# A change to a kernel

A Trainium2 kernel in raw Bass. Each change is traced through the code before it is run; then its result is given, and at the end why.

## The inputs

From the reference program:

~~~python
D_MODEL = 1024
BATCH = 1
SEQ = 512
DEPTH = 1
DEC_BATCH = 8
DEC_SEQ = 4
PAST_LEN = 1024
PAGE_SIZE = 128
HEAD_DIM = 64
CONV_CH = D_MODEL // 4
WINDOWS = (128, 512, 2048)
DILATIONS = (1, 4, 16)
N_DIL_GROUPS = len(WINDOWS)
HEADS_PER_GROUP = (D_MODEL - CONV_CH) // (N_DIL_GROUPS * HEAD_DIM)
N_ATTN_HEADS = N_DIL_GROUPS * HEADS_PER_GROUP
ATTN_WIDTH = N_ATTN_HEADS * HEAD_DIM
N_STEPS = WINDOWS[0] // DILATIONS[0]
N_KEYS = N_STEPS + 1
BLK = 128
CONV_K = 3
N_BUCKETS = 32
MAX_DISTANCE = WINDOWS[-1]
N_EXPERTS = 64
TOP_K = 8
N_ROUTE_GROUPS = 8
TOPK_GROUPS = 4
D_EXPERT = D_MODEL // 4
ROUTED_SCALE = 2.5
MOE_CHUNK = 512
RMS_EPS = 1e-6
N_PROJ = 3 * ATTN_WIDTH + 3 * CONV_CH
kernel_name = 'hymba_dilated_swa_shortconv_moe_step'
~~~

The reference program's inputs, by name, type and shape:

~~~text
x_prompt: float32 [1, 512, 1024]
x_sample: float32 [8, 4, 1024]
c_prompt: float32 [1, 1024]
c_sample: float32 [8, 1024]
cache_k_w128: float32 [1, 8, 128, 4, 64]
cache_v_w128: float32 [1, 8, 128, 4, 64]
cache_k_w512: float32 [1, 8, 512, 4, 64]
cache_v_w512: float32 [1, 8, 512, 4, 64]
cache_k_w2048: float32 [1, 8, 1024, 4, 64]
cache_v_w2048: float32 [1, 8, 1024, 4, 64]
state_conv: float32 [1, 8, 2, 256]
rel_bias: float32 [32, 12]
norm1_g: float32 [1, 1024]
norm2_g: float32 [1, 1024]
w_ada: float32 [1, 1024, 6144]
b_ada: float32 [1, 6144]
w_in: float32 [1, 1024, 3072]
q_norm_g: float32 [1, 64]
k_norm_g: float32 [1, 64]
conv_w: float32 [1, 3, 256]
w_o: float32 [1, 1024, 1024]
w_router: float32 [1, 1024, 64]
b_router: float32 [1, 64]
w_gate_e: float32 [1, 64, 1024, 256]
w_up_e: float32 [1, 64, 1024, 256]
w_down_e: float32 [1, 64, 256, 1024]
w_gate_s: float32 [1, 1024, 256]
w_up_s: float32 [1, 1024, 256]
w_down_s: float32 [1, 256, 1024]
~~~

## The kernel

This version passes the check below. Parts that the changes do not touch are left out, as marked.

~~~python
from contextlib import ExitStack
import numpy as np
import concourse.bass as bass
from concourse import mybir
F32 = mybir.dt.float32
BF16 = mybir.dt.bfloat16
I32 = mybir.dt.int32
ALU = mybir.AluOpType
ACT = mybir.ActivationFunctionType
AX = mybir.AxisListType.X
P = 128
D = 1024
KD = D // P
# ... lines 14 to 16 left out
B = 8
T = 4
NS = B * T
NTOK = SEQ + NS
TILES = 5
SAMPLE = 4
ORDER = [4, 0, 1, 2, 3]
# ... lines 24 to 27 left out
AW = G * GW
CC = 256
NE = 64
# ... lines 31 to 38 left out
ADA_W = 2048
ADA_R = SEC // ADA_W
ADA_C = ADA_W // 512
PJ_W = 384
WO_W = (384, 384, 256)
# ... lines 44 to 49 left out
KEYS = (128, 128, 64)
SEG = tuple(k + NS for k in KEYS)
SOFF = (0, SEG[0], SEG[0] + SEG[1])
SW = sum(SEG)
HROW = D + NE
# ... lines 55 to 167 left out
WIDE = [(g, b) for g in (1, 2) for b in range(B)]
VUNITS = [WIDE[0]]
for _k in range(B):
    VUNITS += [WIDE[_k + 1], (0, _k)]
VUNITS += WIDE[B + 1:]
# ... lines 173 to 177 left out
COPY_UNITS = (2, 5)
COPY_STEPS = range(4, 18, 2)
# ... lines 180 to 187 stand in the diff
    slots = [7, 3, 4, 5, 6, 8, 2, 1]
    chunks = NPROJ // PJ_W
    items += [("proj", 0)]
    slots += [0]
    for c in range(chunks):
        items += [("ada", KD + 2 * c), ("ada", KD + 2 * c + 1)]
        slots += [2, 9]
        if c + 1 < chunks:
# ... lines 196 to 202 stand in the diff
    k_prompt, v_prompt, k_sample, v_sample = (kp0, kp1, kp2), (vp0, vp1, vp2), (ks0, ks1, ks2), (vs0, vs1, vs2)
    k_cache = (a["cache_k_w128"], a["cache_k_w512"], a["cache_k_w2048"])
    v_cache = (a["cache_v_w128"], a["cache_v_w512"], a["cache_v_w2048"])
    mods_d = nc.dram_tensor("mods_d", [1 + B, SEC], F32, kind="Internal").ap()
    new_d = nc.dram_tensor("new_d", [3, NS, AW], F32, kind="Internal").ap()
    bias_d = nc.dram_tensor("bias_d", [G * H, NVEC * VL], F32, kind="Internal").ap()
    h2_d = nc.dram_tensor("h2_d", [TR, HROW], F32, kind="Internal").ap()
    y_d = nc.dram_tensor("y_d", [TR, D], F32, kind="Internal").ap()
    z_d = nc.dram_tensor("z_d", [TR, D], F32, kind="Internal").ap()
# ... lines 212 to 219 left out
    with ExitStack() as ctx:
# ... lines 221 to 241 left out
        m_vr = take(TILES * AW)
        m_kn = take(5 * PJ_W)
        m_mod = take(4 * D)
        m_smp = take(7 * D)
        m_att = take(3072)
# ... lines 247 to 253 stand in the diff
        qT, kT = at(m_qk, 6, NTOK), at(m_qk + 6 * NTOK, 6, NTOK)
        h2T = at(m_qk, KD, NTOK)
        hs = at(m_qk + KD * NTOK, 2, NTOK)
        v_r = at(m_vr, TILES, AW)
        kn = [at(m_kn + PJ_W * i, PJ_W) for i in range(3)]
        sq = [at(m_kn + PJ_W * (3 + i), PJ_W) for i in range(2)]
        wt = [at(m_kn + PJ_W * i, PJ_W) for i in range(2)]
        tb = [at(m_mod + NVEC * P * i, NVEC, P) for i in range(2)]
        vm = at(m_mod + 2 * NVEC * P, GW + B * 2 * T)
        headmask, fold = vm[:, 0:GW], vm[:, GW:].rearrange("p (b s t) -> p b s t", b=B, s=2)
        vmul = [at(m_mod + 2 * NVEC * P + GW + B * 2 * T + GW * i, GW) for i in range(2)]
        part = at(m_mod + 3200, PJ_W, parts=NS)
# ... lines 266 to 272 left out
        m2 = [[at(m_smp + D * (3 * s + i), D) for i in range(3)] for s in range(2)]
# ... lines 274 to 315 left out
        h2_row = [at(m_att + D * i, D) for i in range(2)]
        sg = at(m_cv, 2, NTOK)
        y_row = [at(m_cv + 2 * NTOK + D * i, D) for i in range(2)]
        RW = TILES * NE
        r_sc, r_sel, r_ma, r_mr, r_m, r_g, r_pos, r_t8, r_gt, r_eq = (at(m_vr + RW * i, RW) for i in range(10))
        m_r = m_vr + 10 * RW
        r_gs, r_rank, r_gmb = (at(m_r + 40 * i, 40) for i in range(3))
        r_den = at(m_r + 120, TILES)
# ... lines 324 to 327 left out
        r_mb = r_m.bitcast(BF16)[:, 0:RW]
        e_cmp, e_ge, e_late = r_mr[0:NE, 0:NE], r_sel[0:NE, 0:NE], r_ma
        pos = at(m_vr + 6 * RW, TILES, ROLES * ITERS)
        rT = at(m_vr + 8 * RW, TILES * P, parts=NE)
# ... lines 332 to 354 left out
        pb = [ctx.enter_context(nc.psum_tensor(f"pb{i}", [P, 512], F32)) for i in range(8)]
# ... lines 356 to 362 left out
        s_m1, s_m2, s_wr = sem("s_m1"), sem("s_m2"), sem("s_wr")
# ... lines 364 to 378 left out
        s_S, s_add, s_mx, s_ex, s_P, s_Tp, s_T, s_O, s_Oe = (sem(n) for n in (
            "s_S", "s_add", "s_mx", "s_ex", "s_P", "s_Tp", "s_T", "s_O", "s_Oe"))
        s_wo, s_wg, s_x1 = sem("s_wo"), sem("s_wg"), sem("s_x1")
        s_caches, s_newrows = sem("s_caches"), sem("s_newrows")
        s_vm, s_mask, s_fold = sem("s_vm"), sem("s_mask"), sem("s_fold")
        s_ss2, s_var2, s_sd2, s_h2, s_h2p, s_h2T = (sem(n) for n in (
# ... lines 385 to 387 left out
        s_lg, s_rz, s_sc, s_su, s_sg, s_hs, s_sd_, s_ysh, s_M, s_G, s_gw, s_rT, s_meta = (
            sem(n) for n in ("s_lg", "s_rz", "s_sc", "s_su", "s_sg", "s_hs", "s_sd_", "s_ysh", "s_M", "s_G", "s_gw",
                             "s_rT", "s_meta"))
        s_route, s_pick = sem("s_route"), sem("s_pick")
# ... lines 392 to 400 left out
        items, slots_of = ring_items()
# ... lines 402 to 405 left out
        for n, (kind, i) in enumerate(items):
# ... lines 407 to 417 left out
        def ring_uses(kind, i):
            return items.index((kind, i))
        def ada_after(c):
            return (1, 3) if c < 6 else (0, 1)
        def tok(j):
            return slice(P * j, P * j + (NS if j == SAMPLE else P))
        def nt(j):
            return NS if j == SAMPLE else P
# ... lines 426 to 434 left out
        def _(eng):
# ... lines 436 to 440 left out
            eng.dma_start(b_rows[:], b_ada).then_inc(s_in, 16)
            eng.dma_start(cst[:], a["k_cst"]).then_inc(s_cst, 16)
# ... lines 443 to 449 stand in the diff
                        eng.wait_ge(s_ada, i0 + 1)
# ... lines 451 to 457 stand in the diff
                        eng.wait_ge(s_cT, 1)
                    dst, src = slot[:, 0:ADA_W], w_ada[:, i % KD, ADA_W * (i // KD):ADA_W * (i // KD + 1)]
                elif kind == "proj":
                    dst = slot.rearrange("p (k n) -> p k n", k=KD)
                    src = w_in[:, :, PJ_W * i:PJ_W * (i + 1)]
                elif kind == "wo":
                    dst = slot[:, 0:KD * WO_W[i]].rearrange("p (k n) -> p k n", k=KD)
                    src = w_o[:, :, sum(WO_W[:i]):sum(WO_W[:i + 1])]
                elif kind == "sdown":
                    dst = slot[:, 0:2 * D].rearrange("p (k n) -> p k n", k=2)
                    src = a["w_down_s"].rearrange("z (k p) n -> p (z k) n", p=P)
                else:
# ... lines 470 to 476 stand in the diff
            for tt in range(TILES):
                eng.dma_start(h2_d[tok(tt), D:HROW], r_g[0:nt(tt), NE * tt:NE * (tt + 1)]).then_inc(s_gw, 16)
# ... lines 479 to 491 left out
            load_gu(1, first[1])
            load_dn(0, first[0])
# ... lines 494 to 501 stand in the diff
            eng.wait_ge(s_sd_, 2 * TILES)
            load_gu(3, first[3])
# ... lines 504 to 520 left out
            for tt in ORDER:
                eng.dma_start(yf[tt][0:nt(tt), :], y_d[tok(tt), :]).then_inc(s_yf[tt], 16)
                eng.dma_start(zf[tt][0:nt(tt), :], z_d[tok(tt), :]).then_inc(s_yf[tt], 16)
            for j, tt in enumerate(ORDER):
                eng.wait_ge(s_fin, j + 1)
                eng.dma_start(ys if tt == SAMPLE else yp[tt], yf[tt][0:nt(tt), :]).then_inc(s_yout, 16)
# ... lines 527 to 530 left out
        def _(eng):
# ... lines 532 to 537 left out
            eng.dma_start(gq[:], a["q_norm_g"].to_broadcast([P, DH])).then_inc(s_tables, 16)
            eng.dma_start(gk[:], a["k_norm_g"].to_broadcast([P, DH])).then_inc(s_tables, 16)
            eng.dma_start(br[:], a["b_router"].to_broadcast([P, NE])).then_inc(s_tables, 16)
            eng.wait_ge(s_bev, 5)
            eng.dma_start(bias_d, bv[:]).then_inc(s_bvw, 16)
            def mods_out(r):
                for c in range(ADA_C):
                    c0 = ADA_W * r + 512 * c
                    eng.dma_start(mods_d[:, c0:c0 + 512], msb[32 * c:32 * c + 1 + B, :]).then_inc(s_modw, 16)
# ... lines 547 to 594 left out
            eng.wait_ge(s_add, H)
# ... lines 596 to 598 left out
            eng.wait_ge(s_add, 2 * H)
# ... lines 600 to 691 left out
        def _(eng):
# ... lines 693 to 700 left out
            for q in range(9):
                c0 = 32 * (q % 4)
# ... lines 703 to 750 left out
            for c in range(8):
                for j, tt in enumerate(ORDER if c < 6 else range(3)):
                    n = nt(tt)
                    z = 5 * c + j if c < 6 else 30 + 3 * (c - 6) + j
                    whole = pb[z % 2][0:n, 0:PJ_W]
                    if z < 30 and tt == SAMPLE:
                        eng.wait_ge(s_part, c + 1)
                        whole = part
                    if z == 20:
                        eng.wait_ge(s_ada, 2 * KD)
                        eng.activation(msb[:], pb[5][:, :], ACT.Copy).then_inc(s_msb, 1)
                    if z < 20:
# ... lines 763 to 765 left out
                        eng.activation(sq[z % 2][0:n, :], whole, ACT.Square).then_inc(s_sq, 1)
                        eng.wait_ge(s_var, z + 1)
                        eng.activation(ssq[z % 2][0:n, :], ssq[z % 2][0:n, :], ACT.Sqrt).then_inc(s_sd, 1)
                    elif z < 30:
                        eng.wait_ge(s_pj, pj_done(z))
                        eng.activation(v_r[0:n, tt, PJ_W * (c - 4):PJ_W * (c - 3)], whole,
                                       ACT.Copy).then_inc(s_pjv, 1)
                    elif z < 34:
# ... lines 774 to 776 left out
                        eng.activation(dst[:, SEQ:NTOK], pb[2 + z % 2][:, 0:NS], ACT.Copy).then_inc(s_pjv, 1)
# ... lines 778 to 781 left out
                    if z in COPY_UNITS:
                        eng.dma_start(*copies[FIRST_COPIES + COPY_UNITS.index(z)]).then_inc(s_caches, 16)
# ... lines 784 to 789 left out
            eng.dma_start(new_d[2], v_r[0:NS, SAMPLE, :]).then_inc(s_vout, 16)
            copied = FIRST_COPIES + len(COPY_UNITS)
            eng.wait_ge(s_snew, 1)
            for o in range(2):
                eng.activation(stn[:].rearrange("p g (e o n) -> p o g e n", e=2, o=2)[:, o],
                               pb[6 + o][0:NS, 0:2 * NS * G].rearrange("p (g e n) -> p g e n", g=G, e=2),
                               ACT.Copy).then_inc(s_snT, 1)
            eng.wait_ge(s_snew, 2)
            eng.activation(cso[:], pb[5][0:18, 0:CC], ACT.Copy).then_inc(s_snT, 1)
# ... lines 799 to 803 left out
            for u in range(18):
                if u in COPY_STEPS:
                    eng.dma_start(*copies[copied + COPY_STEPS.index(u)]).then_inc(s_caches, 16)
# ... lines 807 to 811 left out
                if u >= 2:
# ... lines 813 to 815 left out
                    eng.activation(catT[hb:hb + DH, 0:6, P * r:P * (r + 1)].rearrange("p (g e) n -> p e g n", e=2)[:, h // 2],
                                   pb[6][hb:hb + DH, 0:G * P].rearrange("p (g n) -> p g n", g=G),
                                   ACT.Copy).then_inc(s_Oe, 1)
                if u == 1:
                    eng.wait_ge(s_sPTp, 1)
                    eng.activation(spT[:, 0:2, :], pb[7][:, 0:256].rearrange("p (a b) -> p a b", a=2), ACT.Copy)
                    eng.activation(spT[0:64, 2, :], pb[7][0:64, 256:384], ACT.Copy).then_inc(s_sPT, 1)
                if u == 2:
                    eng.wait_ge(s_sPTp, 2)
                    eng.activation(spT[0:NS, 3:6, :], pb[7][0:NS, 0:384].rearrange("p (a b) -> p a b", a=3),
                                   ACT.Copy).then_inc(s_sPT, 1)
                if 1 <= u <= 16:
# ... lines 828 to 833 left out
                    eng.activation(pT_t[i][:, 0:512], pb[4][:, :], ACT.Copy).then_inc(s_T, 1)
                    eng.wait_ge(s_Tp, 2 * u)
                    eng.activation(pT_t[i][:, 512:768], pb[5][:, 0:256], ACT.Copy).then_inc(s_T, 1)
            eng.wait_ge(s_fold, len(WIDE))
            for hh in range(2):
                o = pb[7][DH * hh:DH * (hh + 1), 0:384].rearrange("p (q s n) -> p s q n", q=6, s=2)[:, hh]
                eng.activation(catT[DH * hh:DH * (hh + 1), 0:6, SEQ:NTOK], o, ACT.Copy).then_inc(s_sO, 1)
# ... lines 841 to 843 left out
            for kv, dsts in ((1, k_sample), (2, v_sample)):
                for g in range(G):
                    eng.dma_start(dsts[g][0, :, WB[g] - T:, :, :].rearrange("b t h d -> b t (h d)"),
                                  new_d[kv].rearrange("(b t) n -> b t n", t=T)[:, :, GW * g:GW * (g + 1)]
# ... lines 848 to 885 stand in the diff
                for half in range(2):
                    u = 2 * j + half
                    eng.wait_ge(s_sd_, u + 1)
                    eng.activation(y_row[j % 2][0:nt(tt), 512 * half:512 * half + 512], pb[YB[u % 4]][0:nt(tt), :],
                                   ACT.Copy).then_inc(s_ysh, 1)
                eng.wait_ge(s_ysh, 2 * j + 2)
                eng.dma_start(y_d[tok(tt), :], y_row[j % 2][0:nt(tt), :]).then_inc(s_yw[j % 2], 16)
            def x_evac(t, i):
                eng.wait_ge(s_tp, 6 * i + 2 * t + 1)
                eng.activation(xT[t][:, 0:4, :], pb[4][:, :].rearrange("p (k n) -> p k n", k=4), ACT.Copy
# ... lines 896 to 903 left out
            with eng.Fori(0, groups) as i:
# ... lines 905 to 911 left out
                def y_evac(t):
                    eng.wait_ge(s_dn, 6 * i + 2 * t + 1)
                    eng.activation(yo[t][:, 0:512], pb[2][:, :], ACT.Copy).then_inc(s_ya, 1)
# ... lines 915 to 928 left out
        def _(eng):
            ident, flip = const("ident"), const("flip")
            def turn(dst, src, parts):
                return eng.transpose(dst, src, ident[0:parts, 0:parts])
# ... lines 933 to 936 left out
            for k in range(KD):
                last = turn(pb[6][:, 9 * k:9 * k + 9], csig[:, P * k:P * (k + 1)], 9)
            last.then_inc(s_cT, 1)
            turn(pb[6][:, 192:211], rows19[:, 0:P], 19)
            turn(pb[6][:, 211:230], rows19[:, P:CC], 19)
            turn(pb[6][:, 230:230 + KD], rows8[:, :], KD).then_inc(s_cT, 1)
# ... lines 943 to 957 left out
            for q in range(9):
                if q >= 4:
                    eng.wait_ge(s_bev, q - 3)
                c0 = 32 * (q % 4)
# ... lines 962 to 972 left out
            for g in range(G):
                for t in range(T):
                    c0 = SW * t + SOFF[g]
# ... lines 976 to 996 left out
            def quarters(bank, width, xT, w, done):
                for k in range(KD):
                    c0 = NS * (k % 4)
                    mm = eng.matmul(bank[c0:c0 + NS, 0:width], lhsT=xT[:, k, tok(SAMPLE)], rhs=w[:, k, :],
                                    start=(k < 4), stop=(k >= KD - 4))
                    if k >= KD - 4:
                        mm.then_inc(done, 1)
            def qk_turn(z):
# ... lines 1005 to 1009 left out
                for m in range(3):
                    to, rows = pb[2 + z % 2][:, n * m:n * (m + 1)], kn[z % 3][0:n, P * m:P * (m + 1)]
                    if z < 10 and tt != SAMPLE:
                        last = eng.matmul(to, lhsT=rows, rhs=flip, start=True, stop=True)
                    else:
                        last = turn(to, rows, n)
# ... lines 1016 to 1049 left out
            for h in (0, 2, 1, 3):
                for g in range(G):
                    hb, q = DH * (h % 2), 2 * g + h // 2
                    c0 = 2 * NS * g + NS * (h // 2)
# ... lines 1054 to 1062 left out
            for g in range(G):
                turn(pb[7][:, SOFF[g]:SOFF[g] + KEYS[g]], st[0:KEYS[g], g, :], KEYS[g])
                last = turn(pb[7][:, SOFF[g] + KEYS[g]:SOFF[g] + SEG[g]], stn[:, g, :], NS)
            last.then_inc(s_snew, 1)
# ... lines 1067 to 1079 left out
            def fold_values(m):
# ... lines 1081 to 1087 left out
                mm.then_inc(s_fold, 1)
            for u in range(18):
                if u >= 2:
                    eng.wait_ge(s_add, u - 1)
# ... lines 1092 to 1118 left out
                if u == 1:
                    eng.wait_ge(s_smx, 2)
                    for g in range(G):
                        last = turn(pb[7][0:KEYS[g], P * g:P * (g + 1)], sp[:, SOFF[g]:SOFF[g] + KEYS[g]], P)
                    last.then_inc(s_sPTp, 1)
                if u == 2:
                    eng.wait_ge(s_sPT, 1)
                    for g in range(G):
                        last = turn(pb[7][0:NS, P * g:P * (g + 1)], sp[:, SOFF[g] + KEYS[g]:SOFF[g] + SEG[g]], P)
                    last.then_inc(s_sPTp, 1)
# ... lines 1129 to 1158 left out
                            mm.then_inc(s_Tp, 1)
            fold_values(len(WIDE) - 1)
            eng.wait_ge(s_Oe, 16)
# ... lines 1162 to 1185 stand in the diff
                for k in range(KD):
# ... lines 1187 to 1203 stand in the diff
            eng.wait_ge(s_h2T, 2 * TILES)
            ring_in(n_g)
            ring_in(n_u)
            upper, ones = const("upper"), const("ones")
            def ranks():
                eng.wait_ge(s_M, 2)
                eng.wait_ge(s_hs, 1)
                for j in range(TILES):
                    eng.matmul(pb[3][0:NE, 0:NE], lhsT=onesb[:, 0:NE], rhs=r_mb[:, NE * j:NE * (j + 1)],
                               start=(j == 0), stop=(j == TILES - 1))
                for j in range(TILES):
                    mm = eng.matmul(pb[3][0:NE, NE:NE + 1], lhsT=r_mb[:, NE * j:NE * (j + 1)], rhs=onesb[:, 0:1],
                                    start=(j == 0), stop=(j == TILES - 1))
                mm.then_inc(s_route, 1)
                for k in range(TILES):
                    to = pb[k // 4][0:NE, P * (k % 4):P * (k % 4 + 1)]
                    for j in range(k + 1):
                        mm = eng.matmul(to, lhsT=r_mb[:, NE * j:NE * (j + 1)], rhs=upperb if j == k else onesb,
                                        start=(j == 0), stop=(j == k))
                mm.then_inc(s_route, 1)
            def served(lo, hi):
                at_ = NE if lo == 0 else 0
                eng.matmul(pb[3][at_:at_ + 1, P:P + NE], lhsT=const("iotacol", parts=NE), rhs=e_pick[:, lo:hi],
                           start=True, stop=True).then_inc(s_route, 1)
            def places():
                eng.wait_ge(s_rT, 1)
                for k in range(TILES):
                    to = pb[2][:, P * k:P * (k + 1)] if k < 4 else pb[6][:, 0:P]
                    eng.matmul(to, lhsT=rT[:, P * k:P * (k + 1)], rhs=e_pick, start=True, stop=False)
# ... lines 1233 to 1245 stand in the diff
                                   start=(k == 0), stop=(k == KD - 1))
                    for k in range(KD):
# ... lines 1248 to 1260 stand in the diff
                    eng.wait_ge(s_ysh, u - 3)
                for f in range(2):
                    mm = eng.matmul(pb[YB[u % 4]][0:nt(tt), :], lhsT=hs[:, f, tok(tt)], rhs=wd[:, f, 512 * half:512 * half + 512],
                                    start=(f == 0), stop=(f == 1))
                mm.then_inc(s_sd_, 1)
            def slots(i):
                eng.wait_ge(s_oneh, i + 1)
                for t in range(ET):
                    for k in range(TILES):
# ... lines 1270 to 1284 stand in the diff
            def x_turn(t, i):
                eng.wait_ge(s_ga[t], 16 * i + 16)
                for k in range(KD):
                    mm = turn(pb[4 + k // 4][:, P * (k % 4):P * (k % 4 + 1)], xg[t][:, P * k:P * (k + 1)], P)
# ... lines 1289 to 1353 left out
        def _(eng):
            links = [0]
            def link(ins):
                links[0] += 1
                ins.then_inc(s_link, 1)
                eng.wait_ge(s_link, links[0])
# ... lines 1360 to 1370 left out
            eng.tensor_tensor(ts[:], pb[7][:, 0:SW], const("smask"), ALU.add).then_inc(s_ts, 1)
            eng.wait_ge(s_ss1, TILES)
            eng.tensor_scalar(ss1, ss1, 1.0 / D, EPS, ALU.mult, ALU.add).then_inc(s_var1, 1)
            eng.wait_ge(s_sd1, 1)
            link(eng.reciprocal(rs1, rs1))
            for j, tt in enumerate(ORDER):
# ... lines 1377 to 1379 left out
                eng.tensor_scalar(xn[j % 2][0:n, :], x_t[0:n, tt, :], rs1[0:n, tt:tt + 1], None, ALU.mult).then_inc(s_h, 1)
            eng.wait_ge(s_hTp, 2 * TILES + 1)
            rows_of = pb[5][:, :].rearrange("p (j c r) -> p j c r", j=4, c=ADA_C)
            for a_ in range(2):
                ks = slice(4 * a_, 4 * a_ + 4)
                eng.tensor_copy(shT[:, ks, :], rows_of[:, :, a_, 0:1 + B])
                last = eng.scalar_tensor_tensor(out=scT[:, ks, :], in0=rows_of[:, :, 2 + a_, 0:1 + B], scalar=1.0,
# ... lines 1387 to 1413 left out
            def add_parts(bank, width):
                link(eng.tensor_copy(part[:, 0:width], bank[0:NS, 0:width]))
                for c0 in (NS, 2 * NS, 3 * NS):
                    last = eng.tensor_tensor(part[:, 0:width], bank[c0:c0 + NS, 0:width], part[:, 0:width], ALU.add)
                    if c0 < 3 * NS:
                        link(last)
                return last
            scored = 0
            for c in range(8):
                for j, tt in enumerate(ORDER if c < 6 else range(3)):
# ... lines 1424 to 1431 left out
                    if z < 20:
                        i = z % 2
                        whole = part if tt == SAMPLE else pb[i][0:n, 0:PJ_W]
# ... lines 1435 to 1502 left out
            eng.tensor_reduce(snm, sp[:], AX, ALU.max, negate=True).then_inc(s_smx, 1)
# ... lines 1504 to 1511 left out
            def mask(m):
                if m >= 2:
                    eng.wait_ge(s_fold, m - 1)
                eng.tensor_tensor(vmul[m % 2], pb[2 * (m % 2) + 1][:, GW:2 * GW], headmask, ALU.mult).then_inc(s_mask, 1)
            eng.wait_ge(s_vm, 16)
            for u in range(18):
                if u >= 2:
                    eng.wait_ge(s_spv, SPV[VUNITS.index(WIDE[u - 2])])
                if u < 16:
# ... lines 1521 to 1530 left out
                    eng.tensor_tensor(sc_t[i][:, 512:768].rearrange("p (a b) -> p a b", a=2),
                                      hi[:, 0:256].rearrange("p (a b) -> p a b", a=2), tab[:, 7:9, :], ALU.add
                                      ).then_inc(s_add, 1)
                if 1 <= u <= 16:
                    norm(u - 1)
                if u < 16:
                    eng.wait_ge(s_add, u + 1)
                    eng.tensor_reduce(nmx[:, i:i + 1], sc_t[i][:], AX, ALU.max, negate=True).then_inc(s_mx, 1)
# ... lines 1539 to 1542 left out
            def inverse_rms(j):
                tt = ORDER[j]
                n = nt(tt)
                eng.wait_ge(s_ss2, j + 1)
                eng.tensor_scalar(ss2[0:n, tt:tt + 1], ss2[0:n, tt:tt + 1], 1.0 / D, EPS, ALU.mult, ALU.add
                                  ).then_inc(s_var2, 1)
                eng.wait_ge(s_sd2, j + 1)
                link(eng.reciprocal(rs2[0:n, tt:tt + 1], rs2[0:n, tt:tt + 1]))
                if j == 0:
                    eng.wait_ge(s_m2, 16 * 2 * (T + 1))
            def second_norm(j):
                tt = ORDER[j]
                n, s = nt(tt), int(tt == SAMPLE)
                if j >= 2:
                    eng.wait_ge(s_h2p, 2 * j - 2)
                    eng.wait_ge(s_h2w[j % 2], 16 * (j // 2))
                row = chunked(h2_row[j % 2][0:n, :])
                link(eng.scalar_tensor_tensor(out=row, in0=strided(x_t[0:n, tt, :]), scalar=rs2[0:n, tt:tt + 1],
# ... lines 1561 to 1592 stand in the diff
                return v.rearrange("p (k n) -> p k n", k=TILES)
            link(eng.tensor_tensor(r3(r_sel), r3(r_sc), br[:].unsqueeze(1).to_broadcast([P, TILES, NE]), ALU.add))
            for q in range(TILES * 8):
                last = eng.max(r_t8[:, 8 * q:8 * q + 8], r_sel[:, 8 * q:8 * q + 8])
            link(last)
            t8 = r_t8.rearrange("p (q n) -> p q n", n=8)
            link(eng.tensor_tensor(r_gs, t8[:, :, 0], t8[:, :, 1], ALU.add))
            gs = r_gs.rearrange("p (k g) -> p k g", k=TILES)
            other = gs.unsqueeze(2).to_broadcast([P, TILES, 8, 8])
# ... lines 1602 to 1606 left out
            link(eng.tensor_tensor(r3(r_eq), r3(r_eq), const("tri8").unsqueeze(1).to_broadcast([P, TILES, 64]), ALU.mult))
            link(eng.tensor_tensor(r_gt, r_gt, r_eq, ALU.add))
            link(eng.tensor_reduce(r_rank, r_gt.rearrange("p (q n) -> p q n", n=8), AX, ALU.add))
            link(eng.tensor_scalar(r_gmb, r_rank, 3.5, NEG, ALU.is_ge, ALU.mult))
            link(eng.tensor_tensor(r_ma.rearrange("p (q n) -> p q n", n=8), r_sel.rearrange("p (q n) -> p q n", n=8),
                                   r_gmb.unsqueeze(2).to_broadcast([P, TILES * 8, 8]), ALU.add))
            for k in range(TILES):
                last = eng.max(r_top[:, k, :], r_ma[:, NE * k:NE * (k + 1)])
            link(last)
# ... lines 1616 to 1626 stand in the diff
                eng.tensor_tensor(hs[:, f, 0:SEQ], pb[4 * f + 1][:, :], sg[:, f, 0:SEQ], ALU.mult)
# ... lines 1628 to 1640 stand in the diff
                                     op1=ALU.subtract)
            link(eng.scalar_tensor_tensor(out=e_kcol, in0=pb[3][0:NE, NE:NE + 1], scalar=float(NE),
                                          in1=const("iotacol", parts=NE), op0=ALU.mult, op1=ALU.subtract))
            link(eng.tensor_scalar(e_cmp, e_key, e_kcol, None, ALU.is_gt))
            link(eng.tensor_reduce(e_rank, e_cmp, AX, ALU.add))
            eng.memset(e_from, 0.0)
            eng.tensor_scalar(e_pick[:, 0:NE], iota[:, 0:NE], e_rank, None, ALU.is_equal).then_inc(s_pick, 1)
# ... lines 1648 to 1652 left out
            eng.tensor_reduce(e_units, e_small[:, 0:8], AX, ALU.add).then_inc(s_pick, 1)
            eng.wait_ge(s_route, 3)
# ... lines 1655 to 1657 left out
            eng.wait_ge(s_route, 4)
            begin = pb[2][0:NE, 0:1]
            unit = const("unit", parts=NE)
            eng.wait_ge(s_pick, 2)
            eng.tensor_scalar(e_small[0:1, :], iota[0:1, 0:QUART], float(ROLES), pb[2][0:1, 1:2], ALU.mult, ALU.is_lt)
            eng.tensor_tensor(e_end, begin, e_units, ALU.add)
# ... lines 1664 to 1667 left out
                                          op1=ALU.mult))
            link(eng.tensor_scalar(e_from[:, NE:P], unit, -float(UNIT), e_base, ALU.mult, ALU.add))
            eng.tensor_tensor(e_from[:, NE:P], e_from[:, NE:P], e_pick[:, NE:P], ALU.mult).then_inc(s_pick, 1)
# ... lines 1671 to 1676 stand in the diff
            eng.wait_ge(s_route, 6)
            table = pos.rearrange("p k (c h n) -> p k c h n", c=ROLES, h=2)
            for k0, nk, bank in ((0, 4, pb[2][:, :]), (4, 1, pb[6][:, 0:P])):
                got = bank.rearrange("p (k h u) -> p k h u", k=nk, h=2)
                last = e_late.rearrange("p (k u) -> p k u", k=TILES)[:, k0:k0 + nk]
# ... lines 1682 to 1684 left out
                link(eng.tensor_scalar(last, got[:, :, 1, :], UNIT - FAR, 4.0 * FAR, ALU.is_ge, ALU.mult))
                link(eng.tensor_tensor(table[:, k0:k0 + nk, :, 1, :], by_role(got[:, :, 1, :]), by_role(last), ALU.add))
            def one_hot(i):
                for c, lo, n, p0 in PLACES:
                    at_ = bass.ds(ITERS * c + i, 1) if not isinstance(i, int) else slice(ITERS * c + i, ITERS * c + i + 1)
                    last = eng.tensor_tensor(oneh[:, :, lo:lo + n], pos[:, :, at_].to_broadcast([P, TILES, n]),
                                             const("place")[:, p0:p0 + n].unsqueeze(1).to_broadcast([P, TILES, n]),
                                             ALU.is_equal)
                last.then_inc(s_oneh, 1)
# ... lines 1694 to 1696 left out
            def rows(i):
# ... lines 1698 to 1702 left out
                eng.tensor_tensor(ix, imt[:, 1, :], got[:, :, 1], ALU.add).then_inc(s_ix, 1)
# ... lines 1704 to 1709 left out
            def x_evac(t, i):
# ... lines 1711 to 1713 left out
                for c, lo, hi, _ in PARTS[t]:
                    at_ = bass.ds(ITERS * c + i, 1) if not isinstance(i, int) else slice(ITERS * c, ITERS * c + 1)
                    e = eng.value_load(meta[0:1, at_], min_val=0, max_val=NE - 1)
                    last = eng.tensor_copy(gcol[t][lo:hi, :], xg[t][lo:hi, bass.ds(e + D, 1)])
                last.then_inc(s_gc, 1)
# ... lines 1719 to 1768 left out
            for j, tt in enumerate(ORDER):
# ... lines 1770 to 1773 left out
                eng.tensor_tensor(yf[tt][0:n, :], yf[tt][0:n, :], x_t[0:n, tt, :], ALU.add).then_inc(s_fin, 1)
# ... lines 1775 to 1792 left out
~~~

## The check

Each version is built for the chip and then run in the instruction-level simulator with its race detector on. The run must end, and the outputs must be finite and agree with the reference within bounds. A version can fail by a data race, a semaphore race, a deadlock, NaN or inf, wrong values, a read of memory that it has not written, or a refusal by the build. The simulator fills memory that was never written with NaN and refuses most reads of bytes that still belong to an earlier tile. The race detector takes semaphore waits and drains, with what follows from them, as order. Queue order serves between TensorE's matmuls and transposes, except in the row-tile case below; on another engine it does not order a compute instruction's write after an earlier compute instruction's read, whatever the distance. It also counts as data races, when nothing orders them, two engines on one PSUM bank and 32-partition quadrant, reads included; two matmuls from different row tiles of one tiling mode into one bank and quadrant; and two Pool instructions in which different Q7 cores both read or both write the same 16 partitions, the cores being counted from each operand's start partition. A wait on an engine's compute instruction covers its earlier compute instructions. Most reads of SBUF or PSUM bytes last written under another tensor's name are refused, padding included.

## Change 1, to the kernel above

~~~diff
--- before.py
+++ after.py
@@ -180,8 +180,10 @@
 CONV = (14, 16)
 def pj_done(z):
     return z + 1 + 3 * min(z // 5 + 1, 6)
+WO_UNITS = [(0, j) for j in range(TILES)] + [(o, j) for j in range(TILES) for o in (1, 2)]
 def wo_done(u):
-    return u + 1 + 3 * (u // 5 + 1)
+    return u + 1 + 3 * sum(ORDER[j] == SAMPLE for _, j in WO_UNITS[:u + 1])
+NORMED = ((), (0,), (1,), (2,), (3, 4))
 YB = (0, 1, 4, 5)
 def ring_items():
     items = [("ada", k) for k in range(KD)]
@@ -196,7 +198,7 @@
             items += [("proj", c + 1)]
             slots += [(c + 1) % 2]
     items += [("wo", 0), ("wo", 1), ("wo", 2), ("sgate", 0), ("sup", 0), ("sdown", 0)]
-    slots += [0, 1, 2, 0, 1, 2]
+    slots += [0, 1, 2, 0, 10, 2]
     return items, slots
 def build(nc, a, out):
     (y_p, y_s, kp0, vp0, kp1, vp1, kp2, vp2, conv_p, ks0, vs0, ks1, vs1, ks2, vs2, conv_s) = out
@@ -247,7 +249,7 @@
         m_cv = take(3204)
         ring = [at(m_ring + SLOT * i, SLOT) for i in range(RING)]
         ring += [at(m, ADA_W) for m in (m_mod, m_mod + ADA_W, m_qk + NVEC * VL, m_qk + NVEC * VL + ADA_W, m_cv,
-                                        m_vr + 512, m_att)]
+                                        m_vr + 512, m_att, m_mod + HROW)]
         x_t = tensor(TILES, D)
         hT = at(m_hT, KD, NTOK)
         catT = at(m_hT, KD, NTOK)
@@ -443,7 +445,11 @@
             for r in range(DIL):
                 eng.dma_start(x_t[:, r, :], xp[r]).then_inc(s_x, 16)
             eng.dma_start(x_t[0:NS, SAMPLE, :], xs).then_inc(s_x, 16)
-            for n, (kind, i) in enumerate(items):
+            def ring_load(n):
+                kind, i = items[n]
+                if kind == "sup":
+                    eng.wait_ge(s_add, 16)
+                    eng.wait_ge(s_fold, len(WIDE))
                 if previous_in_slot(n) is not None:
                     k0, i0 = items[previous_in_slot(n)]
                     if k0 == "ada":
@@ -451,7 +457,7 @@
                     elif k0 == "proj":
                         eng.wait_ge(s_pj, pj_done(5 * i0 + 4 if i0 < 6 else 32 + 3 * (i0 - 6)))
                     else:
-                        eng.wait_ge(s_wo, wo_done(5 * i0 + 4))
+                        eng.wait_ge(s_wo, wo_done(WO_UNITS.index((i0, TILES - 1))))
                 slot = ring[slots_of[n]]
                 if kind == "ada":
                     if slots_of[n] == 9:
@@ -470,7 +476,12 @@
                     dst = slot[:, 0:KD * FE].rearrange("p (k n) -> p k n", k=KD)
                     src = a["w_gate_s" if kind == "sgate" else "w_up_s"].rearrange("z (p k) n -> p (z k) n", p=P)
                 eng.dma_start(dst, src).then_inc(s_ring[slots_of[n]], 16)
+            last = ring_uses("sdown", 0)
+            for n in range(last):
+                ring_load(n)
             for j, tt in enumerate(ORDER):
+                if j == TILES - 1:
+                    ring_load(last)
                 eng.wait_ge(s_h2, j + 1)
                 eng.dma_start(h2_d[tok(tt), 0:D], h2_row[j % 2][0:nt(tt), :]).then_inc(s_h2w[j % 2], 16)
             eng.wait_ge(s_G, 1)
@@ -494,8 +505,8 @@
             eng.wait_ge(s_zw, 16)
             eng.wait_ge(s_sca, 32)
             eng.wait_ge(s_scb, 16 * ZW)
+            eng.wait_ge(s_su, 4)
             load_dn(1, first[1])
-            eng.wait_ge(s_su, 4)
             load_gu(2, first[2])
             load_dn(2, first[2])
             load_dn(3, first[3])
@@ -848,38 +859,44 @@
                                   ).then_inc(s_newrows, 16)
             for copy in copies[copied + len(COPY_STEPS):]:
                 eng.dma_start(*copy).then_inc(s_caches, 16)
-            for j, tt in enumerate(ORDER):
-                eng.wait_ge(s_x1, 10 + j + 1)
+            def squares(j):
+                tt = ORDER[j]
+                eng.wait_ge(s_x1, WO_UNITS.index((2, j)) + 1)
                 if j:
                     eng.wait_ge(s_ss2, j)
                 eng.activation(junk[0:nt(tt), :], x_t[0:nt(tt), tt, :], ACT.Square,
                                accum_out=ss2[0:nt(tt), tt:tt + 1]).then_inc(s_ss2, 1)
                 eng.wait_ge(s_var2, j + 1)
                 eng.activation(rs2[0:nt(tt), tt:tt + 1], ss2[0:nt(tt), tt:tt + 1], ACT.Sqrt).then_inc(s_sd2, 1)
-            eng.wait_ge(s_rz, 1)
-            def sigmoid(j):
+            def turned(j):
                 tt = ORDER[j]
-                eng.wait_ge(s_lg, j + 1)
-                eng.activation(r_sc[0:nt(tt), NE * tt:NE * (tt + 1)], pb[4 + j % 2][0:nt(tt), 0:NE], ACT.Sigmoid
-                               ).then_inc(s_sc, 1)
-            for j, tt in enumerate(ORDER):
                 n = nt(tt)
                 for half in range(2):
                     eng.wait_ge(s_h2p, 2 * j + half + 1)
                     eng.activation(h2T[:, 4 * half:4 * half + 4, tok(tt)],
                                    pb[2 + half][:, 0:4 * n].rearrange("p (k n) -> p k n", k=4),
                                    ACT.Copy).then_inc(s_h2T, 1)
-                if j:
-                    sigmoid(j - 1)
+            def sigmoid(j):
+                tt = ORDER[j]
+                eng.wait_ge(s_lg, j + 1)
+                eng.activation(r_sc[0:nt(tt), NE * tt:NE * (tt + 1)], pb[4 + j % 2][0:nt(tt), 0:NE], ACT.Sigmoid
+                               ).then_inc(s_sc, 1)
+            for j in range(TILES):
+                squares(j)
+                for i in NORMED[j]:
+                    turned(i)
+                    if i:
+                        if i == 1:
+                            eng.wait_ge(s_rz, 1)
+                        sigmoid(i - 1)
             sigmoid(TILES - 1)
             for f in range(2):
-                if f:
-                    eng.wait_ge(s_route, 2)
-                    eng.activation(rT[:, 0:512], pb[0][0:NE, :], ACT.Copy)
-                    eng.activation(rT[:, 512:TILES * P], pb[1][0:NE, 0:P], ACT.Copy).then_inc(s_rT, 1)
                 eng.wait_ge(s_su, 2 * f + 1)
                 eng.activation(sg[:, f, 0:SEQ], pb[4 * f][:, :], ACT.Silu)
                 eng.activation(sg[:, f, SEQ:NTOK], pb[4 * f + 2][:, 0:NS], ACT.Silu).then_inc(s_sg, 1)
+            eng.wait_ge(s_route, 2)
+            eng.activation(rT[:, 0:512], pb[0][0:NE, :], ACT.Copy)
+            eng.activation(rT[:, 512:TILES * P], pb[1][0:NE, 0:P], ACT.Copy).then_inc(s_rT, 1)
             for j, tt in enumerate(ORDER):
                 if j >= 2:
                     eng.wait_ge(s_yw[j % 2], 16 * (j // 2))
@@ -1162,24 +1179,34 @@
             eng.wait_ge(s_sO, 2)
             eng.wait_ge(s_conv, 4)
             eng.wait_ge(s_add, 16)
-            for o in range(3):
+            def project(u):
+                o, j = WO_UNITS[u]
+                tt = ORDER[j]
                 n = ring_uses("wo", o)
                 ring_in(n)
                 w = ring[slots_of[n]][:, 0:KD * WO_W[o]].rearrange("p (k n) -> p k n", k=KD)
-                for j, tt in enumerate(ORDER):
-                    u = 5 * o + j
-                    if u >= 2:
-                        eng.wait_ge(s_wg, u - 1)
-                    if tt == SAMPLE:
-                        quarters(pb[u % 2], WO_W[o], catT, w, s_wo)
-                        continue
-                    for k in range(KD):
-                        mm = eng.matmul(pb[u % 2][0:nt(tt), 0:WO_W[o]], lhsT=catT[:, k, tok(tt)], rhs=w[:, k, :],
-                                        start=(k == 0), stop=(k == KD - 1))
-                    mm.then_inc(s_wo, 1)
-            eng.wait_ge(s_wr, 16)
+                if u >= 2:
+                    eng.wait_ge(s_wg, u - 1)
+                if tt == SAMPLE:
+                    quarters(pb[u % 2], WO_W[o], catT, w, s_wo)
+                    return
+                for k in range(KD):
+                    mm = eng.matmul(pb[u % 2][0:nt(tt), 0:WO_W[o]], lhsT=catT[:, k, tok(tt)], rhs=w[:, k, :],
+                                    start=(k == 0), stop=(k == KD - 1))
+                mm.then_inc(s_wo, 1)
+            def second_turn(j):
+                n = nt(ORDER[j])
+                eng.wait_ge(s_h2, j + 1)
+                for k in range(KD):
+                    if k % 4 == 0 and j:
+                        eng.wait_ge(s_h2T, 2 * j - 1 + k // 4)
+                    mm = turn(pb[2 + k // 4][:, n * (k % 4):n * (k % 4 + 1)], h2_row[j % 2][0:n, P * k:P * (k + 1)], n)
+                    if k % 4 == 3:
+                        mm.then_inc(s_h2p, 1)
             def router(j):
                 tt = ORDER[j]
+                if j == 0:
+                    eng.wait_ge(s_wr, 16)
                 eng.wait_ge(s_h2T, 2 * j + 2)
                 if j >= 2:
                     eng.wait_ge(s_sc, j - 1)
@@ -1187,17 +1214,15 @@
                     mm = eng.matmul(pb[4 + j % 2][0:nt(tt), 0:NE], lhsT=h2T[:, k, tok(tt)], rhs=wr[:, k, :],
                                     start=(k == 0), stop=(k == KD - 1))
                 mm.then_inc(s_lg, 1)
-            for j, tt in enumerate(ORDER):
-                n = nt(tt)
-                eng.wait_ge(s_h2, j + 1)
-                for k in range(KD):
-                    if k % 4 == 0 and j:
-                        eng.wait_ge(s_h2T, 2 * j - 1 + k // 4)
-                    mm = turn(pb[2 + k // 4][:, n * (k % 4):n * (k % 4 + 1)], h2_row[j % 2][0:n, P * k:P * (k + 1)], n)
-                    if k % 4 == 3:
-                        mm.then_inc(s_h2p, 1)
-                if j:
-                    router(j - 1)
+            for u in range(TILES):
+                project(u)
+            for j in range(TILES):
+                project(TILES + 2 * j)
+                project(TILES + 2 * j + 1)
+                for i in NORMED[j]:
+                    second_turn(i)
+                    if i:
+                        router(i - 1)
             router(TILES - 1)
             n_g, n_u, n_d = (ring_uses(k, 0) for k in ("sgate", "sup", "sdown"))
             eng.wait_ge(s_wg, 15)
@@ -1233,13 +1258,7 @@
                     mm = eng.matmul(to, lhsT=ones[0:NE, :], rhs=e_from, start=False, stop=True)
                 mm.then_inc(s_route, 1)
             for f in range(2):
-                if f:
-                    ranks()
-                    eng.wait_ge(s_sc, TILES)
                 for q, n in ((0, n_g), (1, n_u)):
-                    if f and q:
-                        eng.wait_ge(s_pick, 1)
-                        served(0, NE)
                     w = ring[slots_of[n]][:, 0:KD * FE].rearrange("p (k n) -> p k n", k=KD)
                     for k in range(KD):
                         eng.matmul(pb[4 * f + q][:, :], lhsT=w[:, k, P * f:P * (f + 1)], rhs=h2T[:, k, 0:SEQ],
@@ -1248,13 +1267,15 @@
                         mm = eng.matmul(pb[4 * f + q + 2][:, 0:NS], lhsT=w[:, k, P * f:P * (f + 1)],
                                         rhs=h2T[:, k, SEQ:NTOK], start=(k == 0), stop=(k == KD - 1))
                     mm.then_inc(s_su, 1)
+            ranks()
+            eng.wait_ge(s_pick, 1)
+            served(0, NE)
             eng.wait_ge(s_pick, 2)
             eng.matmul(pb[2][0:NE, 0:1], lhsT=upper[0:NE, 0:NE], rhs=e_units, start=True, stop=True)
             eng.matmul(pb[2][0:1, 1:2], lhsT=ones[0:NE, 0:1], rhs=e_units, start=True, stop=True
                        ).then_inc(s_route, 1)
             ring_in(n_d)
             wd = ring[slots_of[n_d]][:, 0:2 * D].rearrange("p (k n) -> p k n", k=2)
-            eng.wait_ge(s_hs, 2)
             def shared_down(u):
                 tt, half = ORDER[u // 2], u % 2
                 if u >= 4:
@@ -1270,15 +1291,16 @@
                         mm = eng.matmul(pb[7][:, 2 * P + 3 * t:2 * P + 3 * t + 3], lhsT=oneh[:, k, P * t:P * (t + 1)],
                                         rhs=slotb[:, 3 * k:3 * k + 3], start=(k == 0), stop=(k == TILES - 1))
                 mm.then_inc(s_im, 1)
+            eng.wait_ge(s_pick, 3)
+            served(NE, P)
+            eng.wait_ge(s_sg, 2)
+            places()
+            eng.wait_ge(s_hs, 2)
             for u in range(10):
                 shared_down(u)
-                if u == 0:
-                    eng.wait_ge(s_pick, 3)
-                    served(NE, P)
-                    places()
-                if u == 5:
+                if u == 3:
                     slots(0)
-                if u == 8:
+                if u == 6:
                     eng.wait_ge(s_ix, 1)
                     slots(1)
             eng.wait_ge(s_ysh, 10)
@@ -1561,32 +1583,36 @@
                                               in1=strided(m2[s][1][0:n, :]), op0=ALU.mult, op1=ALU.mult))
                 eng.tensor_tensor(row, row, strided(m2[s][2][0:n, :]), ALU.add).then_inc(s_h2, 1)
             eng.wait_ge(s_g1, 16 * (T + 1))
-            for o in range(3):
-                c0, w = sum(WO_W[:o]), WO_W[o]
-                for j, tt in enumerate(ORDER):
-                    u, n, s = 5 * o + j, nt(tt), int(tt == SAMPLE)
-                    eng.wait_ge(s_wo, wo_done(u))
-                    whole = pb[u % 2][0:n, 0:w]
-                    if s:
-                        link(add_parts(pb[u % 2], w))
-                        whole = part[:, 0:w]
-                    eng.tensor_tensor(wt[u % 2][0:n, 0:w], whole, m2[s][0][0:n, c0:c0 + w], ALU.mult).then_inc(s_wg, 1)
-                    eng.wait_ge(s_wg, u + 1)
-                    eng.tensor_tensor(x_t[0:n, tt, c0:c0 + w], x_t[0:n, tt, c0:c0 + w], wt[u % 2][0:n, 0:w], ALU.add
-                                      ).then_inc(s_x1, 1)
-                    if u in (12, 13):
-                        inverse_rms(u - 12)
-                        second_norm(u - 12)
+            def gated_sum(u):
+                o, j = WO_UNITS[u]
+                c0, w, tt = sum(WO_W[:o]), WO_W[o], ORDER[j]
+                n, s = nt(tt), int(tt == SAMPLE)
+                eng.wait_ge(s_wo, wo_done(u))
+                whole = pb[u % 2][0:n, 0:w]
+                if s:
+                    link(add_parts(pb[u % 2], w))
+                    whole = part[:, 0:w]
+                eng.tensor_tensor(wt[u % 2][0:n, 0:w], whole, m2[s][0][0:n, c0:c0 + w], ALU.mult).then_inc(s_wg, 1)
+                eng.wait_ge(s_wg, u + 1)
+                eng.tensor_tensor(x_t[0:n, tt, c0:c0 + w], x_t[0:n, tt, c0:c0 + w], wt[u % 2][0:n, 0:w], ALU.add
+                                  ).then_inc(s_x1, 1)
+            for u in range(TILES):
+                gated_sum(u)
             eng.wait_ge(s_vout, 16 * (DIL * G + 1))
             link(eng.memset(r_mb, 0.0))
             eng.tensor_copy(onesb, const("ones"))
             link(eng.scalar_tensor_tensor(out=upperb, in0=const("ident"), scalar=-FAR, in1=const("upper"), op0=ALU.mult,
                                           op1=ALU.add))
             eng.memset(r_sc, 0.0).then_inc(s_rz, 1)
-            for j in range(2, TILES):
-                inverse_rms(j)
-            for j in range(2, TILES):
-                second_norm(j)
+            for j in range(TILES):
+                gated_sum(TILES + 2 * j)
+                if j:
+                    inverse_rms(j - 1)
+                gated_sum(TILES + 2 * j + 1)
+                if j:
+                    second_norm(j - 1)
+            inverse_rms(TILES - 1)
+            second_norm(TILES - 1)
             link(eng.tensor_copy(slotb[:, 0:15], const("slot")[:, 0:15]))
             eng.wait_ge(s_sc, TILES)
             def r3(v):
@@ -1616,11 +1642,6 @@
             for k in range(TILES):
                 last = eng.match_replace(r_mr[:, NE * k:NE * (k + 1)], r_top[:, k, :], r_ma[:, NE * k:NE * (k + 1)], 2 * NEG)
             link(last)
-            eng.tensor_tensor(r_mb[:, 0:SAMPLE * NE], r_ma[:, 0:SAMPLE * NE], r_mr[:, 0:SAMPLE * NE], ALU.not_equal
-                              ).then_inc(s_M, 1)
-            eng.tensor_tensor(r_mb[0:NS, SAMPLE * NE:RW], r_ma[0:NS, SAMPLE * NE:RW], r_mr[0:NS, SAMPLE * NE:RW],
-                              ALU.not_equal).then_inc(s_M, 1)
-            eng.wait_ge(s_M, 2)
             def shared_mul(f):
                 eng.wait_ge(s_su, 2 * f + 2)
                 eng.wait_ge(s_sg, f + 1)
@@ -1628,13 +1649,11 @@
                 eng.tensor_tensor(hs[:, f, SEQ:NTOK], pb[4 * f + 3][:, 0:NS], sg[:, f, SEQ:NTOK], ALU.mult
                                   ).then_inc(s_hs, 1)
             shared_mul(0)
-            link(eng.tensor_tensor(r_g, r_sc, r_mb, ALU.mult))
-            link(eng.tensor_reduce(r_den, r3(r_g), AX, ALU.add))
-            link(eng.tensor_scalar(r_den, r_den, 1e-30, None, ALU.max))
-            link(eng.reciprocal(r_den, r_den))
-            link(eng.tensor_scalar(r_den, r_den, 2.5, None, ALU.mult))
-            eng.tensor_tensor(r3(r_g), r3(r_g), r_den.unsqueeze(2).to_broadcast([P, TILES, NE]), ALU.mult
-                              ).then_inc(s_G, 1)
+            eng.tensor_tensor(r_mb[:, 0:SAMPLE * NE], r_ma[:, 0:SAMPLE * NE], r_mr[:, 0:SAMPLE * NE], ALU.not_equal
+                              ).then_inc(s_M, 1)
+            eng.tensor_tensor(r_mb[0:NS, SAMPLE * NE:RW], r_ma[0:NS, SAMPLE * NE:RW], r_mr[0:NS, SAMPLE * NE:RW],
+                              ALU.not_equal).then_inc(s_M, 1)
+            eng.wait_ge(s_M, 2)
             iota = const("iota", parts=NE)
             eng.wait_ge(s_route, 1)
             eng.scalar_tensor_tensor(out=e_key, in0=pb[3][0:NE, 0:NE], scalar=float(NE), in1=iota[:, 0:NE], op0=ALU.mult,
@@ -1671,6 +1690,13 @@
             link(eng.tensor_reduce(e_iters[0:1, :], e_small[0:1, :], AX, ALU.add))
             link(eng.tensor_scalar(meta[0:1, P:P + 1], e_iters[0:1, :], float(QUART), None, ALU.add))
             shared_mul(1)
+            link(eng.tensor_tensor(r_g, r_sc, r_mb, ALU.mult))
+            link(eng.tensor_reduce(r_den, r3(r_g), AX, ALU.add))
+            link(eng.tensor_scalar(r_den, r_den, 1e-30, None, ALU.max))
+            link(eng.reciprocal(r_den, r_den))
+            link(eng.tensor_scalar(r_den, r_den, 2.5, None, ALU.mult))
+            eng.tensor_tensor(r3(r_g), r3(r_g), r_den.unsqueeze(2).to_broadcast([P, TILES, NE]), ALU.mult
+                              ).then_inc(s_G, 1)
             eng.wait_ge(s_route, 5)
             eng.tensor_copy(ids[:, :, 1, :], pb[3][0:1, P:P + NE].rearrange("p (c n) -> p c n", c=ROLES)
                             ).then_inc(s_meta, 1)
~~~

### Trace

1. Hunks in order.
- Constants: `WO_UNITS`, `wo_done` and `NORMED` reorder the output projection.
- Ring: `sup` moves from slot 1 to the new slot 10, at `m_mod + HROW`, 2048 words.
- Sync: `ring_load`. `sup` waits on s_add and s_fold, `sdown` loads before the last h2 store, and `load_dn(1)` goes behind `s_su` 4.
- ScalarE: squares, turned and sigmoid are interleaved; the rT copies follow both Silus.
- TensorE: project, second_turn and router are interleaved on banks 0-1, 2-3 and 4-5. In the shared expert, `ranks()`, `wait_ge(s_sc, TILES)` and `served` leave the f loop. `places` moves before `shared_down`, behind `s_sg` 2.
- VectorE: `gated_sum` is interleaved with the norms, the s_M writes follow `shared_mul(0)`, and r_g is computed after `shared_mul(1)`.

2. Counts of s_wo. The sample tile (j=0) gives four increments through `quarters`. It occurs at u=0, 5 and 6. `wo_done` gives 4 at u=0, 8 at u=4, 12 at u=5, 16 at u=6 and 24 at u=14. The increments sum to 4+4+4+4+8 = 24. `sgate` waits for 8 (unit 4, the last reader of wo 0) and `sdown` for 24 (unit 14, the last reader of wo 2). Both match.

3. Slot 10. It covers m_mod words 1088 to 3136. The tables `tb`, `vm` and `vmul` lie below 3136 if NVEC is 9, as `tab[:, 7:9, :]` suggests; `part` starts at 3200. `sup` needs KD*FE = 2048 words if FE is 256, which fits. Are the old readers finished? VectorE's table adds reach s_add 16, and TensorE's folds reach s_fold 16, after all masks. Both are waited on before the load. The length of `s_ring` is in a line left out. The later expert buffers there are also left out; `load_dn(1)` now waits for `s_su` 4, the last reader of `sup`.

4. Can the interleave deadlock? First trips: TensorE does p5, p6, p7, p8, then `second_turn(0)` waits s_h2 1. VectorE does gs5, gs6, gs7, inverse_rms(0), gs8, second_norm(0). inverse_rms(0) needs `squares(0)`, which waits s_x1 7 (gs6). This closes.
Middle: ScalarE's `squares(2)` waits s_x1 11 (gs10) and s_var2 3 (after gs11). gs11 needs p11, which stands behind second_turn(1) and router(0). Those need s_h2 2 and s_h2T 2, from second_norm(1) and turned(0), both earlier. It proceeds.
Last: `squares(4)` waits s_x1 15 (gs14), with p14 already issued. inverse_rms(4) then gives s_var2 5. second_norm(4) waits s_h2w[0] 32, and sync's store j=2 precedes its `sdown` wait. second_turn(4) waits s_h2T 8 from turned(3). router(3) needs s_sc 2 and router(4) needs s_sc 3. ScalarE ends turned(4), sigmoid(3), sigmoid(4). There is no cycle.

5. Buffers in the interleave. Does `wt[u % 2]` get overwritten before its add has read it? The wait on s_wg u+2 in `gated_sum(u+1)` follows add u in VectorE's stream, and a wait on an engine's compute instruction covers its earlier compute instructions. `part` at u=6 follows the wait for s_wg 6, whose instruction read it. Banks 0/1 are released by `wait_ge(s_wg, u - 1)`. x_t of tile j is complete at s_x1 7+2j. The place of `junk` is left out.

6. Shared expert, first pass. f=0 writes banks 0, 2, 1 and 3. Banks 0/1 were last read by VectorE, closed by s_wg 15. Banks 2/3 were last read by turned(4), closed by s_h2T 10.

7. Shared expert, second pass. f=1 writes `pb[4 * f + q]`, so bank 4 then bank 5, plus 6 and 7. Who last read banks 4 and 5? `sigmoid(j)` reads `pb[4 + j % 2][0:nt(tt), 0:NE]` on ScalarE: j=3 reads bank 5 and j=4 reads bank 4. What orders the new matmuls after these reads? The removed lines did so twice: `eng.wait_ge(s_sc, TILES)`, and `ranks()` with its wait on s_M 2, which VectorE gives only after its own s_sc wait.

8. Remaining waits. router(4) carries s_sc 3, so only sigmoids 0 to 2. After it come s_wg 15, s_h2T 10 and the two `ring_in` waits. s_h2T 10 is raised by turned(4), which ScalarE issues before sigmoid(3) and sigmoid(4), so it covers neither. s_wg 15 comes from gs14, before router(4) had results. The `sgate` load depends on s_wo 8 and the `sup` load on attention, both earlier than these reads. Inside the f loop there is now no wait. f=1, q=0 therefore writes bank 4 with nothing ordering it after sigmoid(4), and q=1 writes bank 5 with nothing after sigmoid(3).

9. Could elapsed time excuse it? The f=0 matmuls take microseconds, so the values may well come out right. The race detector takes waits, not distance, as order. The Trainium skill's PSUM page states that TensorE writing a bank and quadrant while ScalarE reads it is a collision, and asks for a semaphore guard per bank and quadrant. Both accesses cover partitions 0 to 127 of bank 4.

10. Later placements. `ranks()` overwrites banks 3, 0 and 1 after s_hs 1, which implies s_sg 1, so f=0 reads are done. `served(NE, P)` follows s_pick 3. `places()` writes banks 2 and 6; `wait_ge(s_sg, 2)` covers ScalarE's read of bank 6, and s_rT covers the copies from banks 0/1 before `shared_down` reuses them. `shared_down` on 4/5 and `slots` on 7 follow s_hs 2. s_route order 1 to 6 is kept.

11. The late r_g reads r_sc and r_mb. The printed aliases e_cmp, e_ge and e_late sit on r_mr, r_sel and r_ma, not on these. The other e_ buffers are left out. Sync's s_G wait only comes later.

12. Weighing. The counts, the interleave and the later bank reuse close. The unordered pairs are sigmoid(4) against f=1 on bank 4 and sigmoid(3) against f=1 on bank 5. They exist on every schedule, because no wait path joins them. The forecast is a data race on PSUM, reported before any wrong value.

Verdict before the run: it fails with a data race (chance of passing: 6 in 100).

### Result

The version failed with a data race.

~~~text
PsumBankConflict: PSUM bank conflict (core 0): PE WRITE(pb4) and the earlier Activation READ(pb4) both use PSUM bank 4, partitions 0-31, and nothing orders them: the earlier instruction is Activation instruction #278 and engine PE is only synchronized with Activation instructions through #276.
Prior Instruction I-1239 : ACT Activation wait:S[s_lg]>=5 out=[dt.float32@mem_set+20288:[[53100, 128], [1, 64]]] in=[dt.float32@pb4_set:[[512, 128], [1, 64]], 0, 1, 0] func=ActivationFunctionType.Sigmoid  update:S[s_sc]++1
Current Instruction I-2903 :  PE Matmult out=[dt.float32@pb4_set:[[512, 128], [1, 512]]] in=[dt.float32@mem_set+13568:[[53100, 128], [1, 512]], dt.float32@mem_set+128:[[53100, 128], [1, 128]]] start_tensor_calc=True stop_tensor_calc=False tile_size=(128, 128) tile_position=(0, 0) 
~~~

## Trying a fix

Steps 7 and 8 found it: the Sigmoid with `wait:S[s_lg]>=5` is sigmoid(4), Activation #278, and the 512-column matmul into `pb4` opens f=1. PE's order ends at #276, `turned(4)`'s second copy; #277, sigmoid(3), leaves bank 5 equally open.

~~~diff
--- before.py
+++ after.py
@@ -1259,4 +1259,6 @@
                 mm.then_inc(s_route, 1)
             for f in range(2):
+                if f:
+                    eng.wait_ge(s_sc, TILES)
                 for q, n in ((0, n_g), (1, n_u)):
                     w = ring[slots_of[n]][:, 0:KD * FE].rearrange("p (k n) -> p k n", k=KD)
~~~

`s_sc` reaches 5 only with sigmoid(4), so the wait before f=1 covers the reads of banks 4 and 5. ScalarE issues both Sigmoids ahead of its first Silu and they need only `s_lg`, already raised by `router(4)`, so no cycle forms. `ranks()`, `served` and the late Silu order stay as changed. The remaining risk is a race hidden behind this one, in the moved `places` or in the left-out expert buffers beside slot 10. Chance of passing: 85 in 100.

The patched version passed the check.

The patched version passed, though it was not run on a chip. The wait cures the fault: it orders both Sigmoid reads before f=1 and leaves f=0 free to overlap them. What it gives up is f=1 starting before sigmoid(4). The same wait after `router(TILES - 1)` would also serve, but would hold f=0 too. "The late Silu order" is wrong: the change puts both Silus ahead of the rT copies, so the copies come later.

## Why change 1 failed

The rule that decides it comes from the check and the message: two engines on one PSUM bank and quadrant need an order made by waits, reads included. In the passing kernel `eng.wait_ge(s_sc, TILES)` gave it directly, and `ranks()` gave it through `s_M`. The Trainium skill's PSUM page says a TensorE write overlapping a ScalarE read there raises `PSUM_COLLISION`; the f=0 pass stands between, so whether they would overlap on a chip is not run.

The trace in hindsight. The forecast was right. Steps 7 and 8 decided it: the removed waits, then `s_sc` 3 as the highest sigmoid count that TensorE had waited for. Recounted: `wo_done` gives 4, 8, 12, 16, 24 at u = 0, 4, 5, 6, 14; slot 10 spans 1088 to 3136; `squares(0)`, `squares(2)`, `squares(4)` wait for `s_x1` 7, 11, 15.

The result confirms the bank 4 pair. The bank 5 pair with sigmoid(3) was not reported; it follows from the same missing wait, and the patched version orders it. That version's pass shows that, in the simulator, nothing in the lines left out behind step 3 (`s_ring` length, NVEC, FE, expert buffers), step 5 (`junk`) and step 11 (other e_ buffers) makes it fail. Whether the values would have come right without the wait, as step 9 supposes, is not run.

To carry over. When a block is moved out of a matmul loop, list the waits that go with it, and for each PSUM bank and quadrant the loop still writes find the last access, read or write, by each other engine. Some remaining wait or drain must order the loop's write after that access, directly or through a third engine. A wait on that access's own instruction, or on a later compute instruction of the same engine, does so.
